# A change to a kernel

A Trainium2 kernel in Tile. Each change is traced through the code before it is run; then its result is given, and at the end why.

## The inputs

From the reference program:

~~~python
D_MODEL = 1024
BATCH = 1
SEQ = 512
DEPTH = 2
GRID_W = 64
CTX_LEN = 256
NORM_EPS = 1e-6
ROPE_BASE = 10000.0
Q_BLOCK = 128
MLA_HEADS = 6
MLA_Q_RANK = 256
MLA_KV_RANK = 128
MLA_NOPE = 64
MLA_ROPE = 32
MLA_V = 64
MLA_WIDTH = MLA_HEADS * MLA_V
MLA_SCALE = (MLA_NOPE + MLA_ROPE) ** -0.5
SWA_HEADS = 6
SWA_KV_HEADS = 2
SWA_REP = SWA_HEADS // SWA_KV_HEADS
SWA_HEAD_DIM = 64
SWA_WINDOW = 128
SWA_WIDTH = SWA_HEADS * SWA_HEAD_DIM
SWA_SCALE = SWA_HEAD_DIM ** -0.5
CONV_CH = 256
CONV_K = 3
MIX_WIDTH = MLA_WIDTH + SWA_WIDTH + CONV_CH
IN_SPLITS = (MLA_Q_RANK, MLA_KV_RANK, MLA_ROPE, SWA_WIDTH, SWA_KV_HEADS * SWA_HEAD_DIM, SWA_KV_HEADS * SWA_HEAD_DIM, CONV_CH, CONV_CH, CONV_CH)
IN_WIDTH = sum(IN_SPLITS)
N_EXPERTS = 16
EXPERT_FF = 512
EC_CAPACITY_FACTOR = 2
N_MOD = 6
kernel_name = 'hybrid_mla_swa_conv_ec_moe_dit'
_drawn_inputs = setup_inputs
def setup_inputs(seed: int = 0) -> dict:
    key = jax.random.key(seed)
    ks = jax.random.split(key, 21)
    f32 = jnp.float32
    D = D_MODEL
    def nrm(k, shape, scale):
        return jax.random.normal(k, shape, f32) * scale
    def gain(k, shape):
        return 1.0 + 0.02 * jax.random.normal(k, shape, f32)
    return {
        'x': nrm(ks[0], (BATCH, SEQ, D), 1.0),
        'c': nrm(ks[1], (BATCH, D), 1.0),
        'ctx': nrm(ks[2], (BATCH, CTX_LEN, D), 1.0),
        'c_ctx': nrm(ks[3], (D,), 1.0),
        'ada_w': nrm(ks[4], (DEPTH, D, N_MOD * D), 0.5 * D ** -0.5),
        'ada_b': nrm(ks[5], (DEPTH, N_MOD * D), 0.02),
        'norm1_g': gain(ks[6], (DEPTH, D)),
        'w_in': nrm(ks[7], (DEPTH, D, IN_WIDTH), D ** -0.5),
        'mla_q_norm_g': gain(ks[8], (DEPTH, MLA_Q_RANK)),
        'mla_w_uq': nrm(ks[9], (DEPTH, MLA_Q_RANK, MLA_HEADS * (MLA_NOPE + MLA_ROPE)), MLA_Q_RANK ** -0.5),
        'mla_kv_norm_g': gain(ks[10], (DEPTH, MLA_KV_RANK)),
        'mla_w_ukv': nrm(ks[11], (DEPTH, MLA_KV_RANK, MLA_HEADS * (MLA_NOPE + MLA_V)), MLA_KV_RANK ** -0.5),
        'swa_sink': nrm(ks[12], (DEPTH, SWA_HEADS), 0.5),
        'conv_w': nrm(ks[13], (DEPTH, CONV_K, CONV_CH), CONV_K ** -0.5),
        'w_o': nrm(ks[14], (DEPTH, MIX_WIDTH, D), MIX_WIDTH ** -0.5),
        'norm2_g': gain(ks[15], (DEPTH, D)),
        'router_w': nrm(ks[16], (DEPTH, D, N_EXPERTS), D ** -0.5),
        'exp_w_gate': nrm(ks[17], (DEPTH, N_EXPERTS, D, EXPERT_FF), D ** -0.5),
        'exp_w_up': nrm(ks[18], (DEPTH, N_EXPERTS, D, EXPERT_FF), D ** -0.5),
        'exp_w_down': nrm(ks[19], (DEPTH, N_EXPERTS, EXPERT_FF, D), EXPERT_FF ** -0.5),
        'final_norm_g': gain(ks[20], (D,)),
    }
def setup_inputs(seed=0):
    import zlib
    import numpy as np
    out = dict(_drawn_inputs(seed))
    spreads = {}
    factors = {'norm1_g': 5.315,
     'mla_q_norm_g': 26.76,
     'mla_kv_norm_g': 30.87,
     'swa_sink': 8.0,
     'norm2_g': 6.0,
     'final_norm_g': 8.874}
    for name, (base, spread) in spreads.items():
        noise = np.random.default_rng([zlib.crc32(name.encode()), seed]).standard_normal(out[name].shape)
        drawn = base * np.exp(spread * noise) if base else spread * noise
        out[name] = __import__('jax').numpy.asarray(drawn.astype(out[name].dtype))
    for name, factor in factors.items():
        out[name] = (out[name] * factor).astype(out[name].dtype)
    return out
~~~

## The kernel

This version passes the check below. Parts that the changes do not touch are left out, as marked.

~~~python
import math
from contextlib import ExitStack
import concourse.bass as bass
import concourse.tile as tile
from concourse import mybir
from concourse._compat import with_exitstack
from concourse.masks import make_identity
F32 = mybir.dt.float32
F32R = mybir.dt.float32r
I32 = mybir.dt.int32
U32 = mybir.dt.uint32
AF = mybir.ActivationFunctionType
OP = mybir.AluOpType
AX = mybir.AxisListType
PSUM = bass.MemoryType.PSUM
DRAM = bass.MemoryType.DRAM
D = 1024
KD = D // 128
NL, NCX = 512, 256
NT = NL + NCX
TB = NT // 128
CB = NCX // 128
DEPTH = 2
NE = 16
FF = 512
CAPL, CAPC = 64, 32
EPS = 1e-6
MLA_SCALE = 96 ** -0.5
SWA_SCALE = 64 ** -0.5
BIG = -1e30
NWIN = 15
RING_0 = 6
RING_A = 3
RING_B = (3, 9)
RING_D = (8, 7)
AHEAD = 2
PB = 5
PTB = 3
@with_exitstack
def hybrid_kernel(ctx: ExitStack, tc: tile.TileContext, a, out):
    nc = tc.nc
    V, S, G, PE, Q = nc.vector, nc.scalar, nc.gpsimd, nc.tensor, nc.sync
    def early(n):
        def wrap(f):
            def g(*args, **kw):
                with tc.high_priority(n):
                    return f(*args, **kw)
            return g
        return wrap
    def mm(o, l, r, start, stop):
        PE.matmul(o, l, r, start=start, stop=stop, skip_group_check=True)
    def pool(es, name, bufs=1, **kw):
        return es.enter_context(tc.tile_pool(name=name, bufs=bufs, reuse_waits="tile", **kw))
    const = pool(ctx, "const")
    ringa = pool(ctx, "ringa", RING_A)
    cycle = [ringa] * RING_A
    small = pool(ctx, "small", 4)
    mods = pool(ctx, "mods")
    PS = {}
    def psum(es, **kw):
        for tag, (n, bufs) in kw.items():
            PS[tag] = (pool(es, f"ps{tag}", bufs, space=PSUM), n, tag)
    dram = pool(ctx, "dram", space=DRAM)
    def slot(shape):
        cycle.append(cycle.pop(0))
        return cycle[-1].tile(shape, F32, name="slot", tag="slot")
    def more_slots(es, name, n, before, **kw):
        p = pool(es, name, n, **kw)
        at = len(cycle) - before
        cycle[at:at] = [p] * n
        return p
    def fewer_slots(p):
        cycle[:] = [c for c in cycle if c is not p]
    def psn(tag):
        p, n, tag = PS[tag]
        return p.tile([128, n], F32, name=tag, tag=tag)
    def ps_mm():
        return psn("mm")
    def ps_tp():
        return psn("tp")
    def ps_sc():
        return psn("sc")
    def bcast(src, off, parts, n):
        return bass.AP(tensor=src.tensor, offset=src.offset + off, ap=[[0, parts], [1, n]])
    ident = const.tile([128, 128], F32, name="ident")
    make_identity(nc, ident)
    ones = const.tile([128, 1], F32, name="ones")
    V.memset(ones, 1.0)
    mhalf = const.tile([128, 16], F32, name="mhalf")
    V.memset(mhalf, -0.5)
    cT = const.tile([128, KD, 2], F32, name="cT")
    Q.dma_start(cT, a["cc"])
    par = const.tile([128, DEPTH, 27], F32, name="par")
    sink = const.tile([128, DEPTH, 6], F32, name="sink")
    sT = const.tile([128, KD, 32], F32, name="sT")
    V.memset(sT, 0.0)
    S.activation(sT[:, :, 0:2], cT, AF.Silu)
    rw = const.tile([128, DEPTH, KD, NE], F32, name="rw")
    def late_consts():
        Q.dma_start(rw, a["router_w"].rearrange("l (k p) n -> p l k n", p=128))
        Q.dma_start(sink, bass.AP(tensor=a["swa_sink"].tensor, offset=a["swa_sink"].offset,
                                  ap=[[0, 128], [6, DEPTH], [1, 6]]))
        V.tensor_scalar(sink, sink, -1.0, None, op0=OP.mult)
    @early(-400)
    def parts(x, out, hi=None, sub=V):
        (hi or V.tensor_copy)(out[0], x)
        sub.tensor_tensor(out[1], x, out[0].bitcast(F32), op=OP.subtract)
    def rstd_of(ssq, n, inv):
        t = small.tile([128, 16], F32, name="rs_t")
        r = small.tile([128, 16], F32, name="rs_r")
        V.tensor_scalar(t[:, :n], ssq, inv, EPS, op0=OP.mult, op1=OP.add)
        G.tensor_tensor(r[:, :n], t[:, :n], mhalf[:, :n], op=OP.pow)
        return r
    modrow = [dram.tile([2, 6 * D], F32, name=f"modrow{li}") for li in range(DEPTH)]
    tabx = [dram.tile([NT if li == 0 else NL, D], F32, name=f"tabx{li}") for li in range(DEPTH)]
    acc = dram.tile([NT, D], F32, name="acc")
    class Ada:
        def __init__(self, li):
            self.li = li
            self.modT = mods.tile([128, 12, 4, 2], F32, name=f"modT{li}")
        def vec(self, v):
            return self.modT[:, 2 * v:2 * v + 2].rearrange("p n c r -> p (n c) r")
        def scale_of(self, name, v, g):
            t = mods.tile([128, KD, 2], F32, name=f"{name}_{self.li}")
            V.scalar_tensor_tensor(t, self.vec(v), 1.0, g[:, :, None].to_broadcast([128, KD, 2]),
                                   op0=OP.add, op1=OP.mult)
            return t
        def chunk(self, b, k):
            with tc.high_priority(-10 if self.li + b else 0):
                self.chunk_at(b, k)
        def chunk_at(self, b, k):
            if k == 0:
                self.ps = psn("ada")
            w = slot([128, 2048])
            Q.dma_start(w, a["ada_w"][self.li, k * 128:(k + 1) * 128, b * 2048:(b + 1) * 2048])
            if k == 4:
                self.mrow = PS["mrow"].tile([128, 512], F32, name="mrow", bufs=1)
                Q.dma_start(self.mrow, a["ada_b"][self.li, b])
            for q in range(4):
                mm(self.ps[32 * q:32 * q + 32, :512], sT[:, k, :], w[:, q * 512:(q + 1) * 512], k == 0, k == KD - 1)
# ... lines 141 to 156 left out
        def router(self):
            li = self.li
            self.rw, self.rb = [], []
            for r in range(2 if li == 0 else 1):
                wr = mods.tile([128, KD, NE], F32, name=f"wr{r}")
                V.tensor_tensor(wr, rw[:, li], self.a2[:, :, r:r + 1].to_broadcast([128, KD, NE]), op=OP.mult)
                self.rw.append(wr)
                ps = ps_tp()
                for k in range(KD):
                    mm(ps[:, :NE], self.b2[:, k, r:r + 1].to_broadcast([128, 128]), rw[:, li, k, :],
                       k == 0, k == KD - 1)
                rb = mods.tile([128, NE], F32, name=f"rb{r}")
                V.tensor_copy(rb, ps[:, :NE])
                self.rb.append(rb)
        def steps(self, banks):
            for b in banks:
                for k in range(0, KD, 2):
                    yield lambda k=k, b=b: (self.chunk(b, k), self.chunk(b, k + 1))
                yield lambda b=b: self.finish(b)
    def run(main, fill=(), start=0):
        main, fill = list(main), list(fill)
        done = 0
        for i, f in enumerate(main):
            f()
            want = len(fill) * max(0, i + 1 - start) // max(1, len(main) - start)
            while done < want:
                fill[done]()
                done += 1
    xres = ctx.enter_context(ExitStack())
    X = {}
    def layer(li, ada):
        upd = li == 0
        t0 = 0 if upd else NCX
        es = ExitStack()
# ... lines 191 to 196 left out
        def fill_a():
            if upd:
                ada.append(Ada(1))
                yield from m.steps([2])
                yield from ada[1].steps([0, 1, 2])
            for hf, i in ((0, 0), (0, 1), (1, 0)):
                yield lambda hf=hf, i=i: load_wo(hf, i)
        mixp = pool(es, f"mixa{li}")
        mixes = [None, [mixp.tile([128, 2, NT - t0], F32R, name=f"mixa{i}") for i in range(2)]]
        def M(blk, c0, c1):
            return [t[:, blk % 6, c0 - t0:c1 - t0] for t in mixes[blk // 6]]
        wraw, wo = {}, {}
        def load_wo(hf, i):
            wraw[hf, i] = slot([128, 4, 512])
            Q.dma_start(wraw[hf, i], a["wo"][li, hf, i])
        es_o = ExitStack()
        wq = {}
        def small_weights():
            wq["uq"] = outs.tile([128, 2, 6, 128], F32, name="wuq") if upd else slot([128, 2, 6, 128])
            wq["ukv"] = outs.tile([128, 768], F32, name="wukv") if upd else slot([128, 768])
            Q.dma_start(wq["uq"], a["wuq"][li])
            Q.dma_start(wq["ukv"], a["wukv"][li])
        with ExitStack() as es2:
            hin = pool(es2, f"hin{li}")
            PS["mrow"] = hin
            hT = [hin.tile([128, KD, NT], F32R, name=f"hT{i}") for i in range(2)]
            cosS = hin.tile([128, NL], F32, name="cosS")
            sinS = hin.tile([128, NL], F32, name="sinS")
            def tmp(n, name):
                return hin.tile([128, n], F32, name=name, tag="tmp", bufs=6 if upd else 5, padded_shape=[128, D])
# ... lines 227 to 241 left out
            def norm(tb, junk):
                src = xt[tb]
                if not upd:
                    src = X["xc"][tb] if tb < CB else X["xl"][tb - CB]
                sq = small.tile([128, 1], F32, name="ssq")
                S.activation(junk, src.rearrange("p (a b) -> p a b", a=2), AF.Square, accum_out=sq)
                r = rstd_of(sq, 1, 1.0 / D)
                V.tensor_scalar(xt[tb], src, r[:, 0:1], None, op0=OP.mult)
# ... lines 250 to 252 left out
            ropM = outs.tile([128, NL], F32, name="ropM")
            krl, krc = ropM[0:32, :], ropM[32:64, :NCX]
            cqg = outs.tile([128, 2, NT - t0], F32, name="cqg")
            ckvn = outs.tile([128, NT], F32, name="ckvn")
            mk = outs.tile([128, 640], F32, name="mk")
            qst = [outs.tile([128, NT - t0], F32R, name=f"qst{h}") for h in range(6)]
            kst = [[outs.tile([128, NT], F32R, name=f"kst{g}{i}") for i in range(2)] for g in range(2)]
            vs = outs.tile([128, TB, 128], F32, name="vs")
            with tc.high_priority(400):
                run(mod0[-1:])
            def hcols(r, c0, c1, k):
                ps = ps_tp()
                for c in range(c0, c1, 128):
                    PE.transpose(ps[:, c - c0:c - c0 + 128], xt[c // 128][:, k * 128:(k + 1) * 128], ident)
                t = hin.tile([128, NL], F32, name="ht", bufs=2)[:, :c1 - c0]
                S.activation(t, ps[:, :c1 - c0], AF.Identity, bias=m.b1[:, k, r:r + 1], scale=m.a1[:, k, r:r + 1])
                parts(t, [h[:, k, c0:c1] for h in hT], S.copy if r else None)
            W = {}
            def win(i, sub=V):
                if i // 2 not in W:
                    n = min(2, NWIN - i // 2 * 2)
                    W[i // 2] = slot([128, n, KD, 128])
                    Q.dma_start(W[i // 2], a["win"][li, :, i // 2 * 2:i // 2 * 2 + n])
                w = W[i // 2][:, i % 2]
                o = [hin.tile([128, KD, 128], F32R, name=f"w{j}", bufs=2) for j in range(2)]
                parts(w, o, S.copy, sub)
                return o
# ... lines 280 to 293 left out
            def proj_k(ps, w, k, c0, c1):
                for j, (p, q) in enumerate(((0, 0), (0, 1), (1, 0))):
                    mm(ps[:, :c1 - c0], w[p][:, k, :], hT[q][:, k, c0:c1], k + j == 0, k == KD - 1 and j == 2)
            first = {}
            def ctx_sums():
                def start():
                    S.copy(X["yc"][0][64:128], X["y"][64:128])
                    V.tensor_tensor(X["yc"][1][64:128], X["y"][64:128], X["yc"][0][64:128].bitcast(F32), op=OP.subtract)
                def piece(tb, hf):
                    ps, cs = psn("ada"), slice(hf * 512, hf * 512 + 512)
                    for i, y in enumerate(X["yc"]):
                        mm(ps, X["pl"][64:128, tb * 128:(tb + 1) * 128], y[64:128, cs], i == 0, i == 1)
                    x = X["xc"][tb][:, cs]
                    V.tensor_tensor(x, x, ps, op=OP.add)
                def end():
                    for tb in range(CB):
                        norm(tb, tmp(D, "junk").rearrange("p (a b) -> p a b", a=2))
# ... lines 311 to 347 left out
            def do_cq(i):
                pl, pc = proj(i, upd)
                S.activation(sqq[i][:, NCX:], pl, AF.Square)
                V.tensor_scalar(cqg[:, i, NCX - t0:], pl, par[:, li, 16 + i:17 + i], None, op0=OP.mult)
                if upd:
                    S.activation(sqq[i][:, :NCX], pc[:, :NCX], AF.Square)
                    V.tensor_scalar(cqg[:, i, :NCX], pc[:, :NCX], par[:, li, 16 + i:17 + i], None, op0=OP.mult)
            def do_ckv():
                pl, pc = proj(2, True)
                for p, c0, c1 in ((pl, NCX, NT), (pc, 0, NCX)):
                    S.activation(sqq[2][:, c0:c1], p[:, :c1 - c0], AF.Square)
                    V.tensor_scalar(ckvn[:, c0:c1], p[:, :c1 - c0], par[:, li, 18:19], None, op0=OP.mult)
            def do_kr():
                Q.dma_start(ropM[64:128], a["ropM"])
                pl, pc = proj(3, True)
                S.copy(krc, pc[64:96, :NCX])
                tr = tmp(NL, "tr")
                V.tensor_tensor(tr[0:32], pl[96:128, :], ropM[96:128], op=OP.mult)
                V.tensor_tensor(krl, pl[64:96, :], ropM[64:96], op=OP.mult)
                V.tensor_tensor(krl, krl, tr[0:32], op=OP.add)
            def do_stats():
# ... lines 369 to 379 left out
                m.rq = small.tile([128, 16], F32, name="rq")
                V.tensor_scalar(m.rq[:, tq:TB], rstd_of(ps[:, tq:TB], TB - tq, 1.0 / 256)[:, :TB - tq], MLA_SCALE, None,
                                op0=OP.mult)
            def do_norms():
                for c0, c1 in ((NCX, NT), (0, NCX)):
                    for rs, xs in ((m.rk, [ckvn]), (m.rq, [cqg[:, i] for i in range(2)] if upd or c0 else [])):
                        ps = ps_tp()
                        for tb in range(c0 // 128, c1 // 128) if xs else ():
                            PE.transpose(ps[:, tb * 128 - c0:tb * 128 - c0 + 128],
                                         rs[:, tb:tb + 1].to_broadcast([128, 128]), ident)
                        for x in xs:
                            o = 0 if rs is m.rk else t0
                            x = x[:, c0 - o:c1 - o]
                            V.tensor_tensor(x, x, ps[:, :c1 - c0], op=OP.mult)
            pend = []
            def roped(p, dst):
                x = tmp(NL, "rx")
                S.copy(x, p)
                t = tmp(NL, "rt")
                for i in range(4):
                    own, other = [slice(32 * j, 32 * j + 32) for j in (i, i ^ 1)]
                    V.tensor_tensor(t[own], p[other], sinS[other], op=OP.mult)
                G.tensor_tensor(x, x, cosS, op=OP.mult)
                V.tensor_tensor(x, x, t, op=OP.add)
                dst(x, NCX, NT)
            def flush():
                while pend:
                    pend.pop(0)()
            def put_q(j):
                def put(x, c0, c1):
                    for s in range(2):
                        q = qst[3 * s + j][:, c0 - t0:c1 - t0]
                        own, other = slice(64 * s, 64 * s + 64), slice(64 - 64 * s, 128 - 64 * s)
                        S.copy(q[own], x[own])
                        V.tensor_tensor(q[other], x[own], q[own].bitcast(F32), op=OP.subtract)
                return put
            def put_k(x, c0, c1):
                for g in range(2):
                    own, other = slice(64 * g, 64 * g + 64), slice(64 - 64 * g, 128 - 64 * g)
                    hi, lo = [k[:, c0:c1] for k in kst[g]]
                    S.copy(hi[own], x[own])
                    S.copy(hi[other], x[own])
                    V.tensor_tensor(lo[own], x[own], hi[own].bitcast(F32), op=OP.subtract)
                    V.tensor_copy(lo[other], lo[own].bitcast(F32))
            def do_k():
                Q.dma_start(mk, a["mask"])
                Q.dma_start(cosS, a["cosS"])
                Q.dma_start(sinS, a["sinS"])
                pl, pc = proj(4, True)
                put_k(pc[:, :NCX], 0, NCX)
                roped(pl, put_k)
            def do_q(j):
                pl, pc = proj(5 + j, upd)
                flush()
                if upd:
                    put_q(j)(pc[:, :NCX], 0, NCX)
                roped(pl, put_q(j))
# ... lines 437 to 442 left out
                def later():
                    for t0 in range(0, TB, 4):
                        n = min(4, TB - t0)
                        ps = ps_tp()
                        for i in range(n):
                            PE.transpose(ps[:, i * 128:(i + 1) * 128], t[:, (t0 + i) * 128:(t0 + i + 1) * 128], ident)
                        V.tensor_copy(vs[:, t0:t0 + n].rearrange("p a b -> p (a b)"), ps[:, :n * 128])
# ... lines 450 to 452 left out
            Z = {}
            def do_c(i):
                z = Z["z", i] = tmp(NT + 3, "z")
                for c in (0, NCX + 1, NT + 2):
                    G.memset(z[:, c:c + 1], 0.0)
                pl, pc = proj(9 + i, upd)
                flush()
                S.copy(z[:, lz], pl)
                if upd:
                    S.copy(z[:, cz], pc[:, :NCX])
            def do_u(i):
                z = Z["z", i]
                y = Z["y", i] = tmp(NT + 3, "y")
                pl, pc = proj(11 + i, upd)
                V.tensor_tensor(z[:, lz], z[:, lz], pl, op=OP.mult)
                if upd:
                    V.tensor_tensor(z[:, cz], z[:, cz], pc[:, :NCX], op=OP.mult)
                cw = [par[:, li, 19 + 2 * t + i:20 + 2 * t + i] for t in range(3)]
                V.tensor_scalar(y[:, s0:NT + 2], z[:, s0:NT + 2], cw[1], None, op0=OP.mult)
                for t in (0, 2):
                    V.scalar_tensor_tensor(y[:, s0:NT + 2], z[:, s0 - 1 + t:NT + 1 + t], cw[t], y[:, s0:NT + 2],
                                           op0=OP.mult, op1=OP.add)
            def do_b(i):
                y = Z["y", i]
                pl, pc = proj(13 + i, upd)
                V.tensor_tensor(y[:, lz], y[:, lz], pl, op=OP.mult)
                parts(y[:, lz], M(6 + i, NCX, NT), S.copy)
                if upd:
                    V.tensor_tensor(y[:, cz], y[:, cz], pc[:, :NCX], op=OP.mult)
                    parts(y[:, cz], M(6 + i, 0, NCX), S.copy)
# ... lines 483 to 493 left out
        mixes[0] = [mixbp.tile([128, 6, NT - t0], F32R, name=f"mixb{i}") for i in range(2)]
# ... lines 495 to 498 left out
        with ExitStack() as es2:
# ... lines 500 to 502 left out
            kt = [[at.tile([128, NT], F32R, name=f"kt{s}{i}") for i in range(2)] for s in range(2)]
            def keys_setup():
                for s in range(2):
                    for kr, c0, c1 in ((krl, NCX, NT), (krc, 0, NCX)):
                        hi, lo = [k[64:96, c0:c1] for k in kt[s]]
                        S.copy(hi, kr)
                        if s == 0:
                            tr = at.tile([128, NL], F32, name="tr", bufs=2)[64:96, :c1 - c0]
                            S.copy(tr, kr)
                            V.tensor_tensor(lo, tr, hi.bitcast(F32), op=OP.subtract)
                        else:
                            S.copy(lo, kt[0][1][64:96, c0:c1].bitcast(F32))
            va = at.tile([128, TB, 384], F32, name="va")
            def do_va():
                for tb in range(TB):
                    ps = ps_tp()
                    mm(ps[:, :384], ckvn[:, tb * 128:(tb + 1) * 128], wukv[:, 384:], True, True)
                    if tb % 2:
                        S.copy(va[:, tb, :], ps[:, :384])
                    else:
                        V.tensor_copy(va[:, tb, :], ps[:, :384])
            qh = [None, None]
            def prep(hp):
                def queries(s):
                    qh[s] = [at.tile([128, NT - t0], F32R, name=f"qh{s}{i}") for i in range(2)]
# ... lines 528 to 535 left out
                    t1, t2 = [at.tile([128, NL], F32, name="tr", bufs=2) for _ in range(2)]
# ... lines 537 to 543 left out
                def keys():
                    ps = ps_sc()
                    for c0, c1 in ((0, 512), (512, NT)):
                        mm(ps[:, c0:c1], wukv[:, hp * 128:(hp + 1) * 128], ckvn[:, c0:c1], True, True)
                    for s in range(2):
                        parts(ps[64 * s:64 * s + 64, :NT], [k[0:64] for k in kt[s]], S.copy)
                return [lambda: queries(0), keys, lambda: queries(1)]
            O = {}
            class Unit:
                def __init__(self, kind, n, tb):
                    self.kind, self.n, self.tb = kind, n, tb
                    self.lat = tb >= CB
                    if kind == "mla":
                        self.kbs = list(range(TB if self.lat else CB))
                    else:
                        self.kbs = [0, 1]
                        if self.lat:
                            self.kbs = list(range(max(CB, tb - 1), tb + 1)) + [0, 1] + list(range(tb + 1, min(TB, tb + 2)))
                    self.p, self.pt = [], []
                def scores(self):
# ... lines 564 to 572 left out
                    i = 0
                    while i < len(kbs):
                        j = i + 1
                        while j < len(kbs) and j % 4 and kbs[j] == kbs[j - 1] + 1:
                            j += 1
                        for b, (lq, key) in enumerate(pairs):
                            mm(sc[:, i * 128:j * 128], lq, key[:, kbs[i] * 128:(kbs[j - 1] + 1) * 128],
                               b == 0, b == len(pairs) - 1)
                        i = j
                    mx = small.tile([128, 1], F32, name="mx")
                    sm = small.tile([128, 1], F32, name="sm")
                    p = at.tile([128, NT], F32, name="p", tag="p", bufs=PB)
# ... lines 585 to 587 left out
                    else:
                        h = 3 * s + self.n
                        sk = sink[:, li, h:h + 1]
                        mask = mk[:, 128:128 + n] if tb == CB or not self.lat else mk[:, :n]
                        G.tensor_copy(p[:, n:n + 1], sk)
                        V.tensor_tensor_reduce(p[:, :n], sc[:, :n], mask, -SWA_SCALE, sk, OP.add, OP.min, mx)
                        S.activation(p[:, :n + 1], p[:, :n + 1], AF.Exp, bias=mx, scale=-1.0, accum_out=sm)
                    V.reciprocal(sm, sm)
                    (G if s and self.kind == "mla" else V).tensor_scalar(p[:, :n], p[:, :n], sm, None, op0=OP.mult)
                    self.p.append(p)
                def transpose(self):
                    p, nb = self.p[len(self.pt)], len(self.kbs)
                    pt = at.tile([128, TB, 128], F32, name="pt", bufs=PTB)
                    for b0 in range(0, nb, 4):
                        n = min(4, nb - b0)
                        ps = ps_tp()
                        for b in range(n):
                            PE.transpose(ps[:, b * 128:(b + 1) * 128], p[:, (b0 + b) * 128:(b0 + b + 1) * 128], ident)
                        o = pt[:, b0:b0 + n, :].rearrange("p a b -> p (a b)")
                        if b0 == 0:
                            S.copy(o, ps[:, :n * 128])
                        else:
                            V.tensor_copy(o, ps[:, :n * 128])
                    self.pt.append(pt)
                def values(self):
                    tb, kbs, pts = self.tb, self.kbs, self.pt
# ... lines 614 to 619 left out
                    for b, kb in enumerate(kbs):
                        for s in range(2):
                            if self.kind == "mla":
                                v = va[:, kb, (2 * self.n + s) * 64:(2 * self.n + s) * 64 + 64]
                            else:
                                v = vs[:, kb, 64 * s:64 * s + 64]
                            mm(o[64 * s:64 * s + 64, :], v, pts[s][:, b, :], b == 0, b == len(kbs) - 1)
                    if tb == last:
                        blk = self.n if self.kind == "mla" else 3 + self.n
                        parts(O[self.lat][:, :c0 + 128], M(blk, first * 128, (last + 1) * 128), S.copy)
            units, between = [], {}
            for n in range(3):
                for kind in ("swa", "mla"):
                    if kind == "swa":
                        at0 = len(units) + (2 if n else 1)
                        for i, f in enumerate(prep(n)):
                            between.setdefault(at0 + (i if upd else min(i, 1)), []).append(f)
                        if n == 0:
                            between.setdefault(2, []).append(keys_setup)
                            between.setdefault(at0 + 2, []).append(do_va)
                    units += [Unit(kind, n, tb) for tb in ([0, 2, 3, 1, 4, 5] if upd else [2, 3, 4, 5])]
            steps = []
            for i in range(len(units) + AHEAD):
                steps += between.get(i, [])
                new = units[i:i + 1]
# ... lines 645 to 650 left out
        esp.close()
        if not upd:
            X["xces"].close()
        psum(esp, mm=(512, 3), tp=(512, 3), lg=(512, 1))
        if upd:
            xp = pool(xres, "xl", side="right")
            X["xl"] = [xp.tile([128, D], F32, name=f"xl{i}") for i in range(4)]
            X["xces"] = ExitStack()
            xp = pool(X["xces"], "xc", side="right")
            X["xc"] = [xp.tile([128, D], F32, name=f"xc{i}") for i in range(2)]
            X["y"] = xp.tile([128, D], F32, name="y1")
            X["yc"] = [xp.tile([128, D], F32R, name=f"yc{i}") for i in range(2)]
            X["pl"] = xp.tile([128, NCX], F32R, name="pl1")
            for n, src in (("xl", "x"), ("xc", "ctx")):
                for i, t in enumerate(X[n]):
                    Q.dma_start(t, a[src][i * 128:(i + 1) * 128, :])
        es_b = ExitStack()
        ringb = more_slots(es_b, f"ringb{li}", RING_B[li], 3, side="right")
        load_wo(1, 1)
        wgus, wds = {}, {}
        @early(-30)
        def load_gu(e, q=Q):
            wgu = wgus[e] = []
            for w in ("exp_w_gate", "exp_w_up"):
                ws = []
                for k in range(0, KD, 4):
                    t = slot([128, 4, FF])
                    q.dma_start(t, a[w][li, e, k // 4])
                    ws += [t[:, i] for i in range(4)]
                wgu.append(ws)
        def load_d(e, q=Q):
            wd = wds[e] = []
            for k in range(0, 4, 2):
                t = slot([128, 2, D])
                q.dma_start(t, a["exp_w_down"][li, e, k // 2])
                wd += [t[:, 0], t[:, 1]]
        es_r = ExitStack()
        rt = pool(es_r, f"rt{li}", side="right")
        streams = ([2, 3, 4, 5], [0, 1]) if upd else ([2, 3, 4, 5],)
        g1 = []
        for r in range(len(streams)):
            t = rt.tile([128, D], F32, name=f"g1_{r}")
            Q.dma_start(t, bcast(modrow[li], r * 6 * D + 2 * D, 128, D))
            g1.append(t)
        es_w = ExitStack()
        wop = pool(es_w, f"wop{li}", 8, side="right")
        aff = []
        for r, grp in enumerate(streams):
            t = rt.tile([48, len(grp) * 64], F32, name=f"affT{r}")
            G.memset(t, 0.0)
            aff.append(t)
        sq2 = rt.tile([128, TB, 2], F32, name="sq2")
        lgp = rt.tile([128, TB, NE], F32, name="lgp")
        rss = {}
        def xrow(tb):
            return X["xc"][tb] if tb < CB else X["xl"][tb - CB]
        @early(200)
        def split_wo(hf, blk):
            o = [wop.tile([128, 512], F32R, name=f"wo{j}") for j in range(2)]
            parts(wraw[hf, blk // 4][:, blk % 4], o, S.copy)
            wo[blk] = o
        def wo_half(tb, hf, before=None, after=None, fill=()):
            r = 0 if tb >= CB else 1
            ps = ps_mm()
            for blk in range(8):
                if before:
                    before(blk)
                ma, mb = M(blk, tb * 128, (tb + 1) * 128)
                wa, wb = wo[blk]
# ... lines 720 to 723 left out
                if fill and blk in (2, 4, 7):
                    fill.pop(0)()
            t = rt.tile([128, 512], F32, name="t", bufs=2 if upd else 1)
            xh = xrow(tb)[:, hf * 512:(hf + 1) * 512]
# ... lines 728 to 730 left out
            if hf:
                sq = small.tile([128, 1], F32, name="ssq")
                V.tensor_tensor(sq, sq2[:, tb, 0:1], sq2[:, tb, 1:2], op=OP.add)
                rss[tb] = rstd_of(sq, 1, 1.0 / D)
        def route_half(tb, hf):
            r = 0 if tb >= CB else 1
            x = xrow(tb)
            xT = rt.tile([128, 4, 128], F32, name="xT", bufs=2)
            lg = small.tile([128, NE], F32, name="lg")
            def columns():
                ps = ps_tp()
                for k in range(4):
                    PE.transpose(ps[:, k * 128:(k + 1) * 128], x[:, (4 * hf + k) * 128:(4 * hf + k + 1) * 128], ident)
                S.copy(xT.rearrange("p a b -> p (a b)"), ps)
            def logits():
# ... lines 746 to 754 left out
                mx = small.tile([128, 1], F32, name="mx")
                V.tensor_reduce(mx, lg, axis=AX.X, op=OP.max, negate=True)
                sm = small.tile([128, 1], F32, name="sm")
                S.activation(lg, lg, AF.Exp, bias=mx, scale=1.0, accum_out=sm)
                V.reciprocal(sm, sm)
                V.tensor_scalar(lg, lg, sm, None, op0=OP.mult)
                xn = rt.tile([128, D], F32, name="xn", bufs=2)
                S.activation(xn, x, AF.Identity, scale=rs)
# ... lines 763 to 766 left out
            def place():
                if hf == 0:
                    return
                h, i = divmod(tb - CB, 2) if r == 0 else (tb, 0)
                ps = ps_tp()
                PE.transpose(ps[:NE, :128], lg, ident)
                V.tensor_copy(aff[r][32 * h:32 * h + NE, i * 128:(i + 1) * 128], ps[:NE, :128])
# ... lines 774 to 776 left out
        gidx = mods.tile([128, NE], I32, name="gidx")
        gw, slots = [], []
        class Choice:
            def __init__(self, r):
                self.r, self.c = r, 0
                self.val = rt.tile([48, caps[r]], F32, name=f"val{r}")
                self.idx = rt.tile([48, caps[r]], U32, name=f"idx{r}")
                self.a = [aff[r], rt.tile([48, 4 * caps[r]], F32, name=f"affb{r}")]
            def rounds(self, n):
                last = None
                for i in range(n):
                    c, (a0, a1) = self.c, self.a
# ... lines 789 to 797 left out
            def finish(self):
                r, cap, np_ = self.r, caps[self.r], nparts[self.r]
                rows = 128 // np_
                v0, v1 = self.val[0:NE], rt.tile([NE, cap], F32, name="mgv")
                V.tensor_copy(v1, self.val[32:48, ::-1])
                lt = rt.tile([NE, 2, 128], F32, name="lt")
                i0, i1, ge = [rt.tile([NE, cap], F32, name=f"mg{i}") for i in range(3)]
                def wide(x):
                    return x[:, None, :].to_broadcast([NE, np_, cap])
                V.tensor_scalar(i0, self.idx[0:NE], -4.0 * cap, None, op0=OP.add)
                V.tensor_copy(i1, self.idx[32:48, ::-1])
                V.tensor_tensor(ge, v0, v1, op=OP.is_ge)
                V.tensor_tensor(i0, i0, i1, op=OP.subtract)
                V.tensor_tensor(i0, i0, ge, op=OP.mult)
                lw = [lt[:, i].rearrange("p (q c) -> p q c", q=np_) for i in range(2)]
                V.scalar_tensor_tensor(lw[0], wide(i1), 4.0 * cap, wide(i0), op0=OP.add, op1=OP.add)
                V.tensor_tensor(lw[1], wide(v0), wide(v1), op=OP.max)
                ps = ps_tp()
                for i in range(2):
                    PE.transpose(ps[:, i * NE:(i + 1) * NE], lt[:, i, :], ident[:NE, :NE])
                if r == 1:
                    V.tensor_scalar(gidx[64:96], ps[64:96, :NE], float(NL), None, op0=OP.add)
                    st = mods.tile([128, NE // np_], F32, name=f"st{r}")
                    for q in range(np_):
                        V.tensor_copy(st[q * rows:(q + 1) * rows, :], ps[q * rows:(q + 1) * rows, q:NE:np_])
                else:
                    if upd:
# ... lines 825 to 828 left out
                    st = mods.tile([128, NE], F32, name=f"st{r}")
                    V.tensor_copy(st, ps[:, :NE])
                slots.append(st)
                w = mods.tile([128, NE], F32, name=f"gw{r}")
                V.tensor_copy(w, ps[:, NE:2 * NE])
                gw.append(w)
        m.router()
        ch = [Choice(r) for r in range(len(streams))]
        tbs = [tb for grp in streams for tb in grp]
        load_gu(0)
        load_d(0)
        if not upd:
            load_gu(1)
        steps = []
        for hf in range(2):
            for n, tb in enumerate(tbs):
                last = n == len(tbs) - 1
                wo_half(tb, hf, (lambda blk: split_wo(0, blk)) if hf + n == 0 else None,
                        (lambda blk: split_wo(1, blk)) if hf == 0 and last else None, steps)
                steps = route_half(tb, hf)
                if hf and tb < CB:
                    ch[0].rounds(4)
        es_w.close()
        es_m.close()
        es.close()
        es_d = ExitStack()
        ringd = more_slots(es_d, f"ringd{li}", RING_D[li], len(cycle))
        steps[0]()
        steps[1]()
        if upd:
            ch[0].finish()
            steps[2]()
            ch[1].rounds(4)
        else:
            steps[2]()
            ch[0].rounds(8)
# ... lines 865 to 868 left out
        psum(es_x, mm=(512, 2), tp=(512, 3), cb=(512, 3))
        ex = pool(es_x, f"ex{li}", 2, side="right")
        tok = ex.tile([128, NL], F32, name="tok", bufs=1)
        G.iota(tok, pattern=[[1, NL]], base=0, channel_multiplier=0, allow_small_or_imprecise_dtypes=True)
        g2 = [ex.tile([128, 512], F32, name="g2l", bufs=1)]
        for h in range(2):
            Q.dma_start(g2[0][64 * h:64 * h + 64, :], bcast(modrow[li], 5 * D + h * 512, 64, 512))
        if upd:
            g2.append(ex.tile([128, 256], F32, name="g2c", bufs=1))
# ... lines 878 to 880 left out
        def gather(e):
            if not upd and e % 2:
                return
            xg = xgs[e] = ex.tile([ng, D], F32, name="xg", bufs=1)
            c = e if upd else e // 2
            G.indirect_dma_start(out=xg, out_offset=None, in_=tabx[li],
                                 in_offset=bass.IndirectOffsetOnAxis(ap=gidx[:ng, c:c + 1], axis=0))
        def columns(e):
            if not upd and e % 2:
                xgTs[e] = xgTs[e - 1]
                return
            xg = xgs[e]
            xgT = xgTs[e] = ex.tile([128, KD, ng], F32, name="xgT", bufs=1)
# ... lines 894 to 904 left out
        def busy(n):
            ps = ps_tp()
            for i in range(n):
                PE.transpose(ps[:, i % 4 * 128:i % 4 * 128 + 128], ident, ident)
        hids, hTs = {}, {}
        def gate_up(e, r):
            xgT, wgu = xgTs[e], wgus[e]
            ps = ps_mm()
            if r == 0:
                n = FF
                c0 = 0 if upd else (e % 2) * CAPL
                for k in range(KD):
                    for s in range(2):
                        mm(ps[64 * s:64 * s + 64, :], xgT[:, k, c0:c0 + CAPL], wgu[s][k], k == 0, k == KD - 1)
            else:
                n = FF // 2
                for k in range(KD):
                    for q in range(4):
                        mm(ps[32 * q:32 * q + 32, :n], xgT[:, k, CAPL:],
                           wgu[q // 2][k][:, (q % 2) * n:(q % 2 + 1) * n], k == 0, k == KD - 1)
            gh = hids[e, r] = ex.tile([128, FF], F32, name="gh", bufs=2 if upd else 1)
            S.activation(gh[64:128, :n], ps[0:64, :n], AF.Silu)
            V.tensor_tensor(gh[0:64, :n], ps[64:128, :n], gh[64:128, :n], op=OP.mult)
        def hid_t(e, r):
            n = FF if r == 0 else FF // 2
            hid = hids[e, r]
            ps = ps_tp()
            for c in range(n // 128):
                PE.transpose(ps[:, c * 64:c * 64 + 64], hid[0:64, c * 128:(c + 1) * 128], ident[:64, :64])
            hT = hTs[e, r] = ex.tile([128, n // 2], F32, name=f"hTe{r}", bufs=2 if upd else 1)
            S.copy(hT, ps[:, :n // 2])
        Y = {}
        def down(e, r):
            wd, hT = wds[e], hTs[e, r]
            ps = ps_mm()
            np_ = nparts[r]
            n, rows = D // np_, 128 // np_
            for k in range(4):
                o = k * 64 if r == 0 else (k % 2) * 64 + (k // 2) * 32
                for q in range(np_):
                    mm(ps[rows * q:rows * (q + 1), :n], hT[:, o:o + rows], wd[k][:, q * n:(q + 1) * n], k == 0, k == 3)
            if e < in_dram:
                if r == 0:
                    Y["rows"] = ex.tile([ng, D], F32, name="ya")
                t = Y["rows"]
                for q in range(np_):
                    own = slice(rows * q, rows * (q + 1))
# ... lines 952 to 957 left out
            if r == 0:
                t = ex.tile([128, 512], F32, name="yt", bufs=1)
                V.scalar_tensor_tensor(t, ps, gw[0][:, e:e + 1], g2[0], op0=OP.mult, op1=OP.mult)
                y = ex.tile([128, 2, 512], F32R, name="yp", bufs=2 if upd else 3)
# ... lines 962 to 968 left out
            for q in range(np_):
                V.scalar_tensor_tensor(X["y"][i * rows:(i + 1) * rows, q * n:(q + 1) * n], ps[rows * q:rows * (q + 1), :n],
                                       gw[r][rows * q:rows * (q + 1), e:e + 1], g2[r][rows * q:rows * (q + 1), :],
                                       op0=OP.mult, op1=OP.mult)
        def places(r, g):
            nt = NL if r == 0 else NCX
            pl = X["pl"] if r else ex.tile([128, nt], F32R, name=f"pl{r}", bufs=2)
            G.tensor_scalar(pl, tok[:, :nt], slots[r][:, g:g + 1], None, op0=OP.is_equal)
            return pl
        def combine(terms):
            def piece(tb, hf):
                ps = psn("cb")
                for i, (pl, ys) in enumerate(terms):
                    mm(ps, pl[:, tb * 128:(tb + 1) * 128], ys[hf], i == 0, i == len(terms) - 1)
                x = X["xl"][tb][:, hf * 512:(hf + 1) * 512]
                V.tensor_tensor(x, x, ps, op=OP.add)
            for tb in range(len(streams[0])):
                for hf in range(2):
                    yield lambda tb=tb, hf=hf: piece(tb, hf)
        rs = range(len(streams))
        todo, pair = [], []
        in_dram = NE - 2 if upd else 0
        def finish(e, r):
            down(e, r)
            if e < in_dram:
                return
            if r == 0:
                pair.append((places(0, e), [Y[0][:, hf] for hf in range(2)]))
                if e % 2:
                    todo.extend(combine(pair[-2:]))
            elif e == NE - 1:
                places(1, e // 4)
        def final(steps, p):
            fg = p.tile([ng, D], F32, name="xg", bufs=1)
            Q.dma_start(fg, bcast(a["final_norm_g"], 0, 128, D))
            sq2 = p.tile([128, 4, 2], F32, name="sq2f", bufs=1)
            def block(tb):
                x = X["xl"][tb]
                for hf in range(2):
                    steps[2 * tb + hf]()
                    j = p.tile([128, 512], F32, name="gh", bufs=1)
                    S.activation(j, x[:, hf * 512:(hf + 1) * 512], AF.Square, accum_out=sq2[:, tb, hf:hf + 1])
                sq = small.tile([128, 1], F32, name="ssq")
                V.tensor_tensor(sq, sq2[:, tb, 0:1], sq2[:, tb, 1:2], op=OP.add)
                rs = rstd_of(sq, 1, 1.0 / D)
                V.scalar_tensor_tensor(x, x, rs[:, 0:1], fg, op0=OP.mult, op1=OP.mult)
                Q.dma_start(out[tb * 128:(tb + 1) * 128, :], x)
            for tb in range(4):
                block(tb)
        def fill(n):
            for f in todo[:n]:
                f()
            del todo[:n]
# ... lines 1022 to 1025 left out
        for e in range(NE + 1):
            ready = len(todo)
            if e + 1 < NE and e + 1 not in wgus:
                load_gu(e + 1, G if upd and e == 1 else Q)
            if e < NE:
                if e not in wds:
                    load_d(e, Q if upd or e > 1 else G)
                for r in reversed(rs):
# ... lines 1034 to 1052 left out
                    V.tensor_copy(t[:, 0:1], xgTs[NE - 1][:, 0, 0:1])
                    G.dma_start(t, acc[i * 128:(i + 1) * 128, :])
        if upd:
            fill(len(todo))
        else:
            final(todo, ex)
        es_x.close()
        es_b.close()
        es_d.close()
        fewer_slots(ringb)
        fewer_slots(ringd)
    ada = []
    with tc.manual_schedule(engines={mybir.EngineType.PE}):
        for li in range(DEPTH):
            layer(li, ada)
def rope_tables(n, rot):
    import numpy as np
    rows = n // 64
    row = np.repeat(np.arange(rows, dtype=np.float32), 64)
    col = np.tile(np.arange(64, dtype=np.float32), rows)
    nf = rot // 4
    inv = (np.float32(10000.0) ** (-np.arange(nf, dtype=np.float32) / np.float32(nf))).astype(np.float32)
    ang = np.concatenate([row[:, None] * inv, col[:, None] * inv], axis=-1)
    c, s = np.cos(ang).T, np.sin(ang).T
    return (np.concatenate([c, c]).astype(np.float32), np.concatenate([-s, s]).astype(np.float32))
def arrays_of(inputs):
    import numpy as np
    i = {k: np.asarray(v) for k, v in inputs.items()}
    a = {"x": i["x"][0], "ctx": i["ctx"][0], "ada_w": i["ada_w"], "swa_sink": i["swa_sink"],
         "router_w": i["router_w"], "final_norm_g": i["final_norm_g"]}
    for n, rows in (("exp_w_gate", 4), ("exp_w_up", 4), ("exp_w_down", 2)):
        w = i[n].reshape(DEPTH, NE, 2, rows, 128, -1)
        a[n] = w.transpose(0, 1, 2, 4, 3, 5)
    ab = np.zeros((DEPTH, 3, 4, 32, 512), np.float32)
    ab[:, :, :, 0:2] = i["ada_b"].reshape(DEPTH, 3, 4, 1, 512)
    a["ada_b"] = ab.reshape(DEPTH, 3, 128, 512)
    a["cc"] = np.stack([i["c"][0], i["c_ctx"]], -1).reshape(KD, 128, 2).transpose(1, 0, 2)
    def cols(v):
        return v.reshape(DEPTH, -1, 128).transpose(0, 2, 1)
    a["par"] = np.concatenate([cols(i["norm1_g"]), cols(i["norm2_g"]), cols(i["mla_q_norm_g"]),
                               cols(i["mla_kv_norm_g"]), cols(i["conv_w"]),
                               np.zeros((DEPTH, 128, 2), np.float32)], -1)
    wi = i["w_in"].reshape(DEPTH, KD, 128, -1).transpose(0, 2, 1, 3)
    o_kr, o_q, o_k, o_v, o_b, o_c, o_u = 384, 416, 800, 928, 1056, 1312, 1568
    def blk(o):
        return wi[..., o:o + 128]
    def qblk(j):
        return np.concatenate([wi[..., o_q + 64 * j:o_q + 64 * j + 64],
                               wi[..., o_q + 64 * (3 + j):o_q + 64 * (3 + j) + 64]], -1)
# ... lines 1102 to 1105 left out
    a["win"] = np.stack(blocks, 2)
    uq = i["mla_w_uq"].reshape(DEPTH, 2, 128, 6, 96).transpose(0, 2, 1, 3, 4)
    a["wuq"] = np.concatenate([uq, uq[..., 80:96], uq[..., 64:80]], -1)
    ukv = i["mla_w_ukv"].reshape(DEPTH, 128, 6, 2, 64).transpose(0, 1, 3, 2, 4)
    a["wukv"] = ukv.reshape(DEPTH, 128, 768)
    wo = i["w_o"]
    blks = [wo[:, 128 * b:128 * b + 128] for b in range(3)]
    blks += [np.concatenate([wo[:, 384 + 64 * j:448 + 64 * j], wo[:, 576 + 64 * j:640 + 64 * j]], 1) for j in range(3)]
    blks += [wo[:, 768:896], wo[:, 896:1024]]
    wo = np.stack(blks, 1).reshape(DEPTH, 2, 4, 128, 2, 512)
    a["wo"] = wo.transpose(0, 4, 1, 3, 2, 5)
    c, s = rope_tables(NL, 64)
# ... lines 1118 to 1120 left out
    z = np.zeros((128, 128), np.float32)
    q, k = np.arange(128)[:, None], np.arange(128)[None, :]
    before, after = np.where(k >= q, z, np.float32(BIG)), np.where(k <= q, z, np.float32(BIG))
    a["mask"] = np.concatenate([before, z, z, z, after], 1)
    return {k: np.ascontiguousarray(v) for k, v in a.items()}
def program(arrays):
    import concourse.bacc as bacc
    nc = bacc.Bacc("TRN2", target_bir_lowering=False, num_devices=1)
    aps = {n: nc.dram_tensor(f"in_{n}_dram", v.shape, mybir.dt.from_np(v.dtype), kind="ExternalInput").ap()
           for n, v in arrays.items()}
    out = nc.dram_tensor("out_0_dram", (NL, D), F32, kind="ExternalOutput").ap()
    with tile.TileContext(nc) as tc:
        hybrid_kernel(tc, aps, out)
    return nc
def kernel(**inputs):
    from concourse.bass_utils import run_bass_kernel_spmd as run
    arrays = arrays_of(inputs)
    nc = program(arrays)
    r = run(nc, [{f"in_{n}_dram": v for n, v in arrays.items()}], core_ids=[0])
    return r.results[0]["out_0_dram"].reshape(1, NL, D)
~~~

## The check

Each version is built for the chip and then run in the instruction-level simulator with its race detector on. The run must end, and the outputs must be finite and agree with the reference within bounds. A version can fail by a data race, a semaphore race, a deadlock, NaN or inf, wrong values, a read of memory that it has not written, or a refusal by the build. The simulator fills memory that was never written with NaN and refuses most reads of bytes that still belong to an earlier tile. Tile gives a tile its slot at its first write; tiles of one tag take their slots in the order in which the code first writes them, while other ready work may be reordered; a deadlock over slots is found when the kernel is built.

## Change 1, to the kernel above

~~~diff
--- before.py
+++ after.py
@@ -31,8 +31,8 @@
 NWIN = 15
 RING_0 = 6
 RING_A = 3
-RING_B = (3, 9)
-RING_D = (8, 7)
+RING_B = ((3, 0), (1, 4))
+RING_D = ((8, 0), (3, 2))
 AHEAD = 2
 PB = 5
 PTB = 3
@@ -64,13 +64,20 @@
     def slot(shape):
         cycle.append(cycle.pop(0))
         return cycle[-1].tile(shape, F32, name="slot", tag="slot")
-    def more_slots(es, name, n, before, **kw):
+    wide = []
+    def wide_slot(shape):
+        wide.append(wide.pop(0))
+        return wide[-1].tile(shape, F32, name="wslot", tag="wslot")
+    def more_slots(es, name, n, before, cyc=cycle, **kw):
+        if not n:
+            return None
         p = pool(es, name, n, **kw)
-        at = len(cycle) - before
-        cycle[at:at] = [p] * n
+        at = len(cyc) - before
+        cyc[at:at] = [p] * n
         return p
     def fewer_slots(p):
-        cycle[:] = [c for c in cycle if c is not p]
+        for cyc in cycle, wide:
+            cyc[:] = [c for c in cyc if c is not p]
     def psn(tag):
         p, n, tag = PS[tag]
         return p.tile([128, n], F32, name=tag, tag=tag)
@@ -665,7 +672,8 @@
                 for i, t in enumerate(X[n]):
                     Q.dma_start(t, a[src][i * 128:(i + 1) * 128, :])
         es_b = ExitStack()
-        ringb = more_slots(es_b, f"ringb{li}", RING_B[li], 3, side="right")
+        rings = [more_slots(es_b, f"ringb{li}", RING_B[li][0], 3, side="right"),
+                 more_slots(es_b, f"wideb{li}", RING_B[li][1], 0, wide, side="right")]
         load_wo(1, 1)
         wgus, wds = {}, {}
         @early(-30)
@@ -673,6 +681,11 @@
             wgu = wgus[e] = []
             for w in ("exp_w_gate", "exp_w_up"):
                 ws = []
+                if not upd:
+                    t = wide_slot([128, KD, FF])
+                    q.dma_start(t, a[w + "1"][e])
+                    wgu.append([t[:, i] for i in range(KD)])
+                    continue
                 for k in range(0, KD, 4):
                     t = slot([128, 4, FF])
                     q.dma_start(t, a[w][li, e, k // 4])
@@ -852,7 +865,8 @@
         es_m.close()
         es.close()
         es_d = ExitStack()
-        ringd = more_slots(es_d, f"ringd{li}", RING_D[li], len(cycle))
+        rings += [more_slots(es_d, f"ringd{li}", RING_D[li][0], len(cycle)),
+                  more_slots(es_d, f"wided{li}", RING_D[li][1], len(wide), wide)]
         steps[0]()
         steps[1]()
         if upd:
@@ -1059,8 +1073,8 @@
         es_x.close()
         es_b.close()
         es_d.close()
-        fewer_slots(ringb)
-        fewer_slots(ringd)
+        for p in rings:
+            fewer_slots(p)
     ada = []
     with tc.manual_schedule(engines={mybir.EngineType.PE}):
         for li in range(DEPTH):
@@ -1083,6 +1097,9 @@
     for n, rows in (("exp_w_gate", 4), ("exp_w_up", 4), ("exp_w_down", 2)):
         w = i[n].reshape(DEPTH, NE, 2, rows, 128, -1)
         a[n] = w.transpose(0, 1, 2, 4, 3, 5)
+    for n in ("exp_w_gate", "exp_w_up"):
+        a[n + "1"] = i[n][1].reshape(NE, KD, 128, FF).transpose(0, 2, 1, 3)
+        a[n] = a[n][:1]
     ab = np.zeros((DEPTH, 3, 4, 32, 512), np.float32)
     ab[:, :, :, 0:2] = i["ada_b"].reshape(DEPTH, 3, 4, 1, 512)
     a["ada_b"] = ab.reshape(DEPTH, 3, 128, 512)
~~~

### Trace

1. The diff, hunk by hunk.
- Constants: `RING_B` becomes `((3, 0), (1, 4))` and `RING_D` becomes `((8, 0), (3, 2))`, a pair per layer.
- Allocator: a second list `wide` and `wide_slot` (tag `wslot`); `more_slots` gains `cyc=cycle` and an early return; `fewer_slots` filters both lists.
- `rings` replaces `ringb` and opens pools `ringb{li}` and `wideb{li}`.
- `load_gu`: in layer 1 one DMA of `[128, KD, FF]` per matrix instead of two of `[128, 4, FF]`.
- `rings += [...]`: pools `ringd{li}` and `wided{li}`.
- The tail removes every pool in `rings` from the lists.
- Host: new arrays `exp_w_gate1` and `exp_w_up1`; the old two are cut to `[:1]`.
No PSUM tag, explicit semaphore or matmul is edited.

2. Host layout. The old array reshapes rows as `(2, 4, 128)` and transposes `(0, 1, 2, 4, 3, 5)`, so `[l, e, h, p, r, f]` is row `(4h + r)*128 + p`. The new one is `i[n][1].reshape(NE, KD, 128, FF).transpose(0, 2, 1, 3)`, so `[e, p, k, f]` is row `k*128 + p`. With k = 4h + r these agree: k=0 is rows 0..127, k=5 is rows 640..767, k=7 is rows 896..1023. `i` is still the dictionary of inputs at that point, and `i[n][1]` is layer 1. Every key reaches `program` through `arrays.items()`, so `a["exp_w_gate1"]` has a DRAM tensor holding those bytes. `arrays_of` is partly left out, but its return line makes each array contiguous.

3. Does layer 0 read past the cut array? It indexes `a[w][li, e, k // 4]` with li = 0, and `[:1]` keeps index 0. With li = 1, `if not upd` takes the other arm and `continue` skips the old loop. No printed line reads `a["exp_w_gate"][1]`.

4. Shapes of the new DMA. `a[w + "1"][e]` is `[128, 8, 512]`, and `wide_slot([128, KD, FF])` is the same F32 shape: 16 KiB contiguous per partition on both sides, issued on Q. That is far below the 65,535 descriptors per engine that the Trainium skill's DMA page gives as the limit. The consumer is `wgu[s][k]` in `gate_up`; `wgu.append([t[:, i] for i in range(KD)])` gives s=0 gate, s=1 up and eight `[128, 512]` slices. The r == 1 arm, which slices columns, needs two streams and runs only when `upd`.

5. Space. A slot is at most 2048 F32 = 8 KiB and a wide slot is 4096 F32 = 16 KiB. Layer 1 right side: before 9*8 = 72 KiB, now 1*8 + 4*16 = 72. Left side: before 7*8 = 56, now 3*8 + 2*16 = 56. Layer 0: 3 and 8 slots as before, with `if not n: return None` opening no wide pool. Growth is zero.

6. List handling. `cyc=cycle` binds the list object; `cycle[at:at]`, `cyc[:] =`, `append` and `pop` all change it in place, so the default never goes stale. At layer 0's end `fewer_slots(None)` filters on `c is not None` and drops nothing. `wide` is empty when layer 1 begins; `wideb1` goes in at `len(wide) - 0 = 0`, four entries, before `load_gu(0)` first pops. `rings` is local to `layer`, and both closes happen before the pools leave the lists, with no slot call between.

7. Pool nesting. On the right, `ringb1` then `wideb1` enter `es_b`, ahead of `rt`, `wop` and `ex`; `es_b.close()` comes after `es_x.close()` and unwinds them in reverse. On the left, `ringd1` and `wided1` share `es_d`. The stack discipline holds.

8. Slot order in layer 1, narrow ring. Taking ringa as the remaining cycle, since the opening of the RING_0 pool is unprinted, the cycle after insertion is [b, A, A, A]. `load_wo(1, 1)` takes b and `load_d(0)` takes two A. Can `load_d(0)` wait for itself? Its A slots follow earlier `load_wo` tiles, freed by `split_wo`, which stands later in the code. Those splits read `wraw` tiles whose loads precede `load_d(0)`: (0,0), (0,1), (1,0) in `fill_a` and (1,1) just above. The `g1` loads also come before it. Thus nothing the freeing work needs sits behind the waiting DMA; `load_gu(1)`, queued behind it, is first needed in the expert loop. The old sizes put the last two tiles of `load_gu(1)` in the same position: 1 + 4 + 2 + 4 = 11 tiles against nine b slots. The edge closes without a cycle.

9. Is `split_wo(1, ·)` blocked instead? It needs `wop` slots freed by hf = 0 matmuls and the (1,0), (1,1) loads; none depends on d0. Closed.

10. Narrow ring in the expert loop. After three calls the list is [A, b, A, A]; `ringd1` at index 0 makes [d, d, d, A, b, A, A], seven slots, two per expert. d1 takes d, d; d2 takes d, A; d3 takes b, A; d4 takes A, d. The b slot follows wo(1,1), split already. d3's A follows d0's first half and d4's A follows d0's second, both read by `down(0)`. The loop runs to `NE + 1`, and the left-out body fixes the exact lag of `down`, but seven slots cover three and a half experts. Closed as far as printed lines reach.

11. Wide ring. gu0 and gu1 take the four wb slots. `wided1` at index 0 gives [wd, wd, wb, wb, wb, wb]; gu2 takes wd, wd, gu3 reuses gu0's pair, gu4 gu1's, gu15 gu12's. At trip e the call is `load_gu(e + 1)`, which needs the readers of gu(e-2) done. `gate_up(e - 2)` belongs to an earlier trip; three experts are resident against a prefetch of one. At e = 14, gu15 waits for gu12's matmuls; at e = 15 no load follows. Could the old total have allowed deeper prefetch that left-out lines rely on? A call such as `load_gu(2)` before the loop fits the two wd slots. Closed.

12. Ordering of reuse. One DMA writes each whole wide tile, and the gate slices or the up slices are views of it, so each matmul depends on its tile's DMA, and the next occupant of the slot waits for the tile's readers. Pool memory taken from closed attention pools is covered by the same tile tracking. No unwritten byte of the tile is read, since all 8 * 512 columns are loaded.

13. Weighing. The riskiest new access is the d0 load into ringa while `wo` tiles are live; it closes because `load_wo(1, 1)` and the `g1` DMAs precede it and `split_wo` needs nothing later. Values agree by step 2 and bytes by step 5. The remaining doubt is the unprinted part of the expert loop. The forecast is a pass.

Verdict before the run: it passes the check (chance of passing: 89 in 100).

### Result

The version passed the check. It also gave the right result on a Trainium2 chip.

## Why change 1 passed

A near version deadlocked:

~~~text
DeadlockException: Deadlock detected!
Tile wslot_3916 (needed by I-3917, InstDMACopy from kernel.py::684) is waiting for a slot of tag 'wslot' (without tag= or offset=, a tile's tag is its name) of pool 'wideb0' (bufs=1); all of that tag's slots are held by wslot_3914.
Tile slot_5047 (needed by I-5048, InstDMACopy from kernel.py::690) is waiting for a slot of tag 'slot' (without tag= or offset=, a tile's tag is its name) of pool 'ringa' (bufs=3); all of that tag's slots are held by slot_3918, slot_3920, slot_4904.
[cut]
~~~

From that version to this one:

~~~diff
--- before.py
+++ after.py
@@ -32,6 +32,6 @@
 RING_0 = 6
 RING_A = 3
-RING_B = ((1, 1), (1, 4))
-RING_D = ((0, 4), (3, 2))
+RING_B = ((3, 0), (1, 4))
+RING_D = ((8, 0), (3, 2))
 AHEAD = 2
 PB = 5
@@ -681,7 +681,15 @@
             wgu = wgus[e] = []
             for w in ("exp_w_gate", "exp_w_up"):
-                t = wide_slot([128, KD, FF])
-                q.dma_start(t, a[w][li, e, 0])
-                wgu.append([t[:, i] for i in range(KD)])
+                ws = []
+                if not upd:
+                    t = wide_slot([128, KD, FF])
+                    q.dma_start(t, a[w + "1"][e])
+                    wgu.append([t[:, i] for i in range(KD)])
+                    continue
+                for k in range(0, KD, 4):
+                    t = slot([128, 4, FF])
+                    q.dma_start(t, a[w][li, e, k // 4])
+                    ws += [t[:, i] for i in range(4)]
+                wgu.append(ws)
         def load_d(e, q=Q):
             wd = wds[e] = []
@@ -1087,7 +1095,10 @@
     a = {"x": i["x"][0], "ctx": i["ctx"][0], "ada_w": i["ada_w"], "swa_sink": i["swa_sink"],
          "router_w": i["router_w"], "final_norm_g": i["final_norm_g"]}
-    for n, rows, cols in (("exp_w_gate", 8, 512), ("exp_w_up", 8, 512), ("exp_w_down", 2, 1024)):
-        w = i[n].reshape(DEPTH, NE, -1, rows, 128, cols)
+    for n, rows in (("exp_w_gate", 4), ("exp_w_up", 4), ("exp_w_down", 2)):
+        w = i[n].reshape(DEPTH, NE, 2, rows, 128, -1)
         a[n] = w.transpose(0, 1, 2, 4, 3, 5)
+    for n in ("exp_w_gate", "exp_w_up"):
+        a[n + "1"] = i[n][1].reshape(NE, KD, 128, FF).transpose(0, 2, 1, 3)
+        a[n] = a[n][:1]
     ab = np.zeros((DEPTH, 3, 4, 32, 512), np.float32)
     ab[:, :, :, 0:2] = i["ada_b"].reshape(DEPTH, 3, 4, 1, 512)
~~~

The fragile place is the count of wide slots when `load_gu(0)` runs. `gate_up` reads `wgu[s][k]` for s = 0 and 1 inside one k loop, so an expert's gate and up tiles must be resident together.

In the near version `RING_B = ((1, 1), (1, 4))` gave layer 0 one wide slot, and both of expert 0's `wide_slot` calls fell on `wideb0`, since `wided0` opened only after the `wo_half` loop. The message names this: `wslot_3916` waits for `wideb0` (bufs=1), held by `wslot_3914`. `load_gu(0)` makes the first two `wide_slot` calls, so those are expert 0's up and gate. In the k loop the gate's later matmuls stand behind the up tile's first one, so the gate's slot is never freed.

The `ringa` line likely follows from it: `slot_5047` is a later expert's down weight, and holders `slot_3918` and `slot_3920` are likely expert 0's down halves.

Here layer 0 has `(3, 0)` and `(8, 0)`, and `if not upd:` keeps it on narrow slots. Layer 1 has four wide slots before `load_gu(0)` and `load_gu(1)`, exactly two experts, then two more from `wided1`. The rule, that tiles whose matmuls alternate inside one k loop need slots at once where PE's order is fixed, as `tc.manual_schedule` fixes it for gate and up here, comes from the code; the message confirms it.

The trace in hindsight. Step 11 decided it: gu0 and gu1 take the four `wideb1` slots, gu2 the two `wided1` slots, and gu3 reuses gu0's pair. Recounted, that is 6 slots, three experts, with the load at trip e waiting on gu(e-2).

Step 5's 72 and 56 KiB, step 8's 11 tiles and step 10's rotation recount correctly.

Step 8 rested on the unprinted RING_0 pool, and steps 10 and 11 on the left-out loop body. The pass settles the doubt over how far `down` lags, for these ring sizes.

To carry over. When a ring is split into pools of wider slots, count each layer's slots in the pools open at the first loads, and check that they hold every tile that one matmul group reads before any of them can be freed.
